# A change to a kernel

A Trainium2 kernel in raw Bass. Each change is traced through the code before it is run; then its result is given, and at the end why.

## The inputs

From the reference program:

~~~python
D_MODEL = 1024
BATCH = 1
SEQ = 128
DEPTH = 1
DEC_BATCH = 1
DEC_SEQ = 1024
PAST_LEN = 128
GRID_W = 64
GLA_HEADS = 4
GLA_KEY = D_MODEL // 2
GLA_VAL = D_MODEL
GLA_DK = GLA_KEY // GLA_HEADS
GLA_DV = GLA_VAL // GLA_HEADS
GATE_RANK = 16
GLA_TAU = 16.0
GLA_CHUNK = 64
S5_WIDTH = D_MODEL
S5_GROUP = 16
S5_GROUPS = S5_WIDTH // S5_GROUP
S5_STATE = 64
S5_CHUNK = 128
LRU_WIDTH = 3 * D_MODEL // 2
LRU_BLOCK = 128
LRU_BLOCKS = LRU_WIDTH // LRU_BLOCK
LRU_CONV = 4
LRU_C = 8.0
MLP_HIDDEN = 4 * D_MODEL
ALPHA = (2.0 * DEPTH) ** 0.25
BETA = (8.0 * DEPTH) ** -0.25
IN_WIDTHS = (GLA_KEY, GLA_KEY, GLA_VAL, GLA_VAL, 2 * GATE_RANK, S5_WIDTH, LRU_WIDTH, LRU_WIDTH, 3 * D_MODEL)
IN_COLS = sum(IN_WIDTHS)
kernel_name = "hybrid_gla_s5_rglru_flow_step"
F32 = jnp.float32
~~~

The reference program's inputs, by name, type and shape:

~~~text
x_prompt: float32 [1, 128, 1024]
x_sample: float32 [1, 1024, 1024]
state_gla: float32 [1, 1, 2, 4, 128, 256]
state_s5_re: float32 [1, 1, 2, 64, 64]
state_s5_im: float32 [1, 1, 2, 64, 64]
state_lru: float32 [1, 1, 2, 1536]
c: float32 [1, 1024]
c_ctx: float32 [1024]
w_ada: float32 [1, 1024, 6144]
b_ada: float32 [1, 6144]
w_in: float32 [1, 1024, 10272]
gla_w_gate: float32 [1, 2, 16, 512]
gla_b_gate: float32 [1, 2, 512]
gla_norm_g: float32 [1, 1024]
s5_lam_re: float32 [1, 2, 64, 64]
s5_lam_im: float32 [1, 2, 64, 64]
s5_log_step: float32 [1, 2, 64]
s5_b_re: float32 [1, 64, 64, 16]
s5_b_im: float32 [1, 64, 64, 16]
s5_c_re: float32 [1, 64, 16, 64]
s5_c_im: float32 [1, 64, 16, 64]
s5_d: float32 [1, 1024]
s5_w_glu: float32 [1, 1024, 1024]
lru_conv_w: float32 [1, 4, 1536]
lru_conv_b: float32 [1, 1536]
lru_w_a: float32 [1, 2, 12, 128, 128]
lru_b_a: float32 [1, 2, 1536]
lru_w_i: float32 [1, 2, 12, 128, 128]
lru_b_i: float32 [1, 2, 1536]
lru_lam: float32 [1, 2, 1536]
w_br_gla: float32 [1, 1024, 1024]
w_br_s5: float32 [1, 1024, 1024]
w_br_lru: float32 [1, 1536, 1024]
w_out: float32 [1, 1024, 1024]
ln1_g: float32 [1, 1024]
ln1_b: float32 [1, 1024]
ln2_g: float32 [1, 1024]
ln2_b: float32 [1, 1024]
w_mlp_in: float32 [1, 1024, 4096]
w_mlp_out: float32 [1, 4096, 1024]
~~~

## The kernel

This version passes the check below. Parts that the changes do not touch are left out, as marked.

~~~python
from contextlib import ExitStack
import numpy as np
import concourse.bass as bass
from concourse import mybir
F32 = mybir.dt.float32
F32R = mybir.dt.float32r
I32 = mybir.dt.int32
ALU = mybir.AluOpType
ACT = mybir.ActivationFunctionType
P = 128
D = 1024
KD = D // P
TC = 128
# ... lines 14 to 16 left out
BW = T // NB
# ... lines 18 to 26 left out
GCH = 64
NPAIR = T // P
LBLK = 12
CONV = 4
LRU_C = 8.0
NMOD1 = 3 * KD
NMOD2 = NMOD1 + KD
LXW = T + 6
LXC = 2
LXS = TC + 5
# ... lines 37 to 42 left out
NCH = T // SCH
# ... lines 44 to 48 left out
UW = 1024
# ... lines 50 to 53 left out
    def __init__(self, eng, sem, i=0, per=0):
        self.eng, self.sem, self.base, self.per, self.n = eng, sem, i * per, per, 0
# ... lines 56 to 75 left out
        self.nc, self.ctx, self.dram = nc, ctx, dram
        self.zero = ctx.enter_context(nc.sbuf_tensor("zero", [P, 1], F32))[:, 0:1]
        self.psum = ctx.enter_context(nc.psum_tensor("bank", [P, 8 * 512], F32))
        self.bank = [self.psum[:, i * 512:(i + 1) * 512] for i in range(8)]
        self.stage, self.sems = 1, []
    def sem(self, name):
        self.sems.append(self.nc.alloc_semaphore(name=f"stage{self.stage}_{name}"))
        return self.sems[-1]
# ... lines 84 to 87 left out
class Stream:
    def __init__(self, core, ctx, name, raw_width=UW):
        nc = core.nc
        self.core = core
        self.memory = ctx.enter_context(nc.sbuf_tensor(f"{name}_raw", [P, 2 * raw_width], F32))
        self.raw = [self.memory[:, s * raw_width:s * raw_width + UW] for s in range(2)]
        self.hi = [ctx.enter_context(nc.sbuf_tensor(f"{name}_hi{s}", [P, UW], F32R)) for s in range(2)]
        self.lo = [ctx.enter_context(nc.sbuf_tensor(f"{name}_lo{s}", [P, UW], F32R)) for s in range(2)]
# ... lines 96 to 99 left out
        self.bank_free = [core.sem(f"{name}_bank_free{s}") for s in range(2)]
    def prime(self, sync):
        sync.sem_inc(self.split_done, 2)
        sync.sem_inc(self.proj_done, PROJ0)
        sync.sem_inc(self.bank_free[0], 3)
        sync.sem_inc(self.bank_free[1], 3)
    def load(self, sync, u, par, src, width=UW):
        sync.wait_ge(self.split_done, u + 1)
        sync.dma_start(self.raw[par][:, 0:width], src).then_inc(self.raw_in[par], 16)
    def split(self, pool, u, par, q, groups_before, width=UW, used=None):
# ... lines 110 to 120 left out
    def project(self, pe, u, par, q, rhi, rlo, set_=None, nk=KD, k0=0, wait_split=True, start=True, stop=True,
# ... lines 122 to 125 left out
        for b in range(NB):
            if start:
                sem, base = free or (self.bank_free[set_], 3 * q)
# ... lines 129 to 131 left out
            for k in range(nk):
                w = slice((k0 + k) * P, (k0 + k + 1) * P)
                for n, (wt, r) in enumerate(((self.hi, rhi), (self.hi, rlo), (self.lo, rhi))):
                    mm = pe.matmul(out, wt[par][:, w], r[:, k, cols],
                                   start=(start and k == 0 and n == 0), stop=(stop and k == nk - 1 and n == 2))
            mm.then_inc(self.proj_done, 1)
def modulate(core, hhi, hlo, mod, csilu):
    nc, dram = core.nc, core.dram
    with ExitStack() as ctx:
        ctx.callback(core.end_stage)
        def sb(name, shape, dt=F32):
            return ctx.enter_context(nc.sbuf_tensor(name, shape, dt))
        def sem(name):
            return core.sem(name)
        NSLOT = 8
        NADA = NMOD1
        ada = [sb(f"ada{s}", [P, UW]) for s in range(NSLOT)]
# ... lines 149 to 151 left out
        bada = sb("bada", [P, 6 * KD])
        pos_r = sb("pos_r", [P, KD // 2, ROWS])
        pos_c = sb("pos_c", [P, KD // 2, GRID_W])
        small_in, x_in, silu_done, mod_mm, pos_done = (
            sem(n) for n in ("small_in", "x_in", "silu_done", "mod_mm", "pos_done"))
        ada_in = [sem(f"ada_in{s}") for s in range(NSLOT)]
        dve_step, h_done, hi_done, lo_done = (
            sem(n) for n in ("dve_step", "h_done", "hi_done", "lo_done"))
        with nc.Block() as block:
            @block.sync
            def _(sync):
                sync.dma_start(cvec[:], dram["cvec"]).then_inc(small_in, 16)
                sync.dma_start(bada[:], dram["bada"]).then_inc(small_in, 16)
                sync.dma_start(pos_r[:], dram["pos_r"]).then_inc(small_in, 16)
                sync.dma_start(pos_c[:], dram["pos_c"]).then_inc(small_in, 16)
                for m in range(NADA):
                    if m == NSLOT:
                        sync.dma_start(x[:], dram["x_t"].rearrange("k p t -> p k t")).then_inc(x_in, 16)
                    if m >= NSLOT:
                        sync.wait_ge(mod_mm, m - NSLOT + 1)
                    sync.dma_start(ada[m % NSLOT][:], dram["w_ada"][m]).then_inc(ada_in[m % NSLOT], 16)
            @block.gpsimd
            def _(pool):
                pool.memset(core.zero, 0.0)
            @block.tensor
            def _(pe):
                pe.wait_ge(silu_done, 1)
                for m in range(NADA):
                    pe.wait_ge(ada_in[m % NSLOT], 16 * (m // NSLOT + 1))
                    for k in range(KD):
                        mm = pe.matmul(core.bank[m // (2 * KD)][:, 2 * m:2 * m + 2], ada[m % NSLOT][:, k * P:(k + 1) * P],
                                       csilu[:, k, :], start=(k == 0), stop=(k == KD - 1))
                    mm.then_inc(mod_mm, 1)
            @block.scalar
            def _(act):
                act.wait_ge(small_in, 64)
                act.activation(csilu[:], cvec[:], ACT.Silu).then_inc(silu_done, 1)
                for k in range(KD):
                    act.wait_ge(h_done, k + 1)
                    act.activation(hhi[:, k, :], h[k % 2][:], ACT.Copy).then_inc(hi_done, 1)
            @block.vector
            def _(dve):
                step = Chain(dve, dve_step)
                dve.wait_ge(small_in, 64)
                dve.wait_ge(x_in, 16)
                for k in range(KD):
                    xs = x[:, k, TC:].rearrange("p (r c) -> p r c", c=GRID_W)
                    dve.tensor_tensor(xs, xs, grid_table(pos_r, pos_c, k), ALU.add).then_inc(pos_done, 1)
                def take(bank, lo, hi):
                    dve.wait_ge(mod_mm, hi)
                    step(dve.tensor_tensor(
                        mod[:, lo:hi, :], core.bank[bank][:, 2 * lo:2 * hi].rearrange("p (m c) -> p m c", c=2),
                        bada[:, lo:hi].unsqueeze(2).to_broadcast([P, hi - lo, 2]), ALU.add))
                take(0, 0, 2 * KD)
                step(dve.tensor_scalar(mod[:, KD:2 * KD, :], mod[:, KD:2 * KD, :], 1.0, None, ALU.add))
                dve.wait_ge(pos_done, KD)
                for k in range(KD + 1):
                    if k < KD:
                        if k >= 2:
                            dve.wait_ge(lo_done, k - 1)
                        for c, cols in ((0, slice(0, TC)), (1, slice(TC, T))):
                            ins = dve.tensor_scalar(h[k % 2][:, cols], x[:, k, cols], mod[:, KD + k, c:c + 1],
                                                    mod[:, k, c:c + 1], ALU.mult, ALU.add)
                        ins.then_inc(h_done, 1)
                    if k:
                        dve.wait_ge(hi_done, k)
                        dve.tensor_tensor(hlo[:, k - 1, :], h[(k - 1) % 2][:], hhi[:, k - 1, :].bitcast(F32),
                                          ALU.subtract).then_inc(lo_done, 1)
                take(1, 2 * KD, NADA)
def lru(core, hhi, hlo, mod, csilu):
    nc, dram = core.nc, core.dram
    with ExitStack() as ctx:
        ctx.callback(core.end_stage)
        def sb(name, shape, dt=F32):
            return ctx.enter_context(nc.sbuf_tensor(name, shape, dt))
        def sem(name):
            return core.sem(name)
        S = Stream(core, ctx, "lru")
        lw_raw = sb("lw_raw", [P, 4 * P])
        lw_hi = sb("lw_hi", [P, 4 * P], F32R)
# ... lines 232 to 239 stand in the diff
        z = sb("lru_z", [P, LBLK, 2])
        s1 = sb("lru_s1", [P, LBLK, 2])
        s2 = sb("lru_s2", [P, LBLK, 2])
        acc = sb("lru_acc", [P, LBLK, 2])
        tiny = sb("lru_tiny", [P, 1])
        lx = sb("lx", [P, LXW])
        ly = [sb(f"ly{s}", [P, T]) for s in range(2)]
        xc = [sb(f"xc{s}", [P, XCW]) for s in range(2)]
        xc_hi = sb("xc_hi", [P, T], F32R)
        xc_lo = sb("xc_lo", [P, T], F32R)
        rt = [sb(f"rt{d}", [P, T]) for d in range(2)]
        it = [sb(f"it{d}", [P, T]) for d in range(2)]
        at = [sb(f"at{d}", [P, T]) for d in range(2)]
        ht = [sb(f"ht{d}", [P, T]) for d in range(2)]
        y = sb("lru_y", [P, T])
        fin = sb("lru_fin", [P, 2, LBLK])
        (params_in, head_s, front_s, tail_s, act_s, lw_in, lw_hi_done, lw_done, conv_done, xh_done, xl_done,
         lru_mm, lbank_free, s_done, f_done, b_done, dir_done, y_done, y_out, fin_out, zero_done, z_done, c_done) = (
            sem(n) for n in (
                "params_in", "head_s", "front_s", "tail_s", "act_s", "lw_in", "lw_hi_done", "lw_done",
                "conv_done", "xh_done", "xl_done", "lru_mm", "lbank_free", "s_done", "f_done", "b_done", "dir_done", "y_done",
                "y_out", "fin_out", "zero_done", "z_done", "c_done"))
        with nc.Block() as block:
            @block.sync
            def _(sync):
# ... lines 265 to 271 stand in the diff
                def loads(i):
                    if not isinstance(i, int):
                        S.load(sync, 2 * i, 0, dram["lru_units"][bass.ds(2 * i, 1)].rearrange("a p n -> (a p) n"))
# ... lines 275 to 286 stand in the diff
            @block.gpsimd
            def _(pool):
                pool.memset(lx[:], 0.0).then_inc(zero_done, 1)
                pool.memset(tiny[:], 1e-30).then_inc(zero_done, 1)
                with pool.Fori(0, LBLK) as i:
                    for j in range(2):
                        S.split(pool, 2 * i + j, j, i, 3 * (2 * i + j) - 3)
                    pool.wait_ge(lw_in, 16 * i + 16)
                    pool.wait_ge(lru_mm, 12 * i + 2)
                    pool.tensor_tensor(lw_hi[:], lw_raw[:], core.zero.to_broadcast([P, 4 * P]),
                                       ALU.add).then_inc(lw_hi_done, 1)
                    pool.wait_ge(lw_hi_done, i + 1)
                    pool.tensor_tensor(lw_lo[:], lw_raw[:], lw_hi[:].bitcast(F32),
                                       ALU.subtract).then_inc(lw_done, 1)
            @block.tensor
            def _(pe):
# ... lines 303 to 308 stand in the diff
                        w = slice((g // NB) * P, (g // NB + 1) * P)
                        cols = slice(g % NB * BW, (g % NB + 1) * BW)
                        pe.wait_ge(lbank_free, 12 * i + g + 1)
                        out = core.bank[6 + g % 2][:, 0:BW]
# ... lines 313 to 327 stand in the diff
                act.sem_inc(b_done, 2)
                act.sem_inc(dir_done, 2)
                act.wait_ge(params_in, 16)
                lam = params[:, :, PC_C:PC_C + 2]
                st = Chain(act, act_s)
                st(act.activation(z[:], lam, ACT.Abs))
                act.activation(z[:], z[:], ACT.Exp, scale=-1.0).then_inc(z_done, 1)
                HEAD, PER = 1, 6
                def front_x(i):
                    proj = 6 * i + PROJ0
                    act.wait_ge(conv_done, i + 1)
                    act.wait_ge(S.proj_done, proj + 1)
                    act.activation(lx[:, LXC:LXC + TC], core.bank[0][:, 0:TC], ACT.Copy)
                    act.activation(lx[:, LXS:LXS + BW - TC], core.bank[0][:, TC:BW], ACT.Copy).then_inc(S.bank_free[0], 1)
                    for b in (1, 2):
                        act.wait_ge(S.proj_done, proj + b + 1)
                        c0 = LXS + b * BW - TC
                        act.activation(lx[:, c0:c0 + BW], core.bank[b][:, 0:BW], ACT.Copy).then_inc(S.bank_free[0], 1)
                def front_y(i, par):
                    proj = 6 * i + PROJ0
                    if not isinstance(i, int) or i:
                        act.wait_ge(y_done, i)
                    for b in range(NB):
                        act.wait_ge(S.proj_done, proj + 3 + b + 1)
                        act.activation(ly[par][:, b * BW:(b + 1) * BW], core.bank[3 + b][:, 0:BW],
                                       ACT.Gelu_apprx_tanh).then_inc(S.bank_free[1], 1)
                        if b == 0:
                            act.wait_ge(conv_done, i + 2)
                            act.wait_ge(lru_mm, 12 * i + 2)
                            act.activation(xc_hi[:, 0:TC], xc[par][:, 0:TC], ACT.Copy)
                            act.activation(xc_hi[:, TC:T], xc[par][:, XCS:XCS + TS], ACT.Copy).then_inc(xh_done, 1)
                def tail(i, par, last=False):
                    st = Chain(act, act_s, i, PER)
                    st.base = st.base + HEAD
                    prm = prms[par]
                    for g in range(12):
                        q = g // NB
                        d = q // 2
                        if g % 6 == 0:
                            act.wait_ge(b_done, 2 * i + d + 1)
                        elif g % 6 == 3:
                            act.wait_ge(dir_done, 2 * i + d + 1)
                        dst = rt[d] if q % 2 == 0 else it[d]
                        col = (PC_BA if q % 2 == 0 else PC_BI) + d
                        act.wait_ge(lru_mm, 12 * i + g + 3)
                        act.activation(dst[:, g % NB * BW:(g % NB + 1) * BW], core.bank[6 + g % 2][:, 0:BW],
                                       ACT.Sigmoid, bias=prm[:, col:col + 1]).then_inc(lbank_free, 1)
                    act.wait_ge(lbank_free, 12 * i + 14)
                    act.wait_ge(y_done, i + 1)
                    act.dma_start(dram["y_lru"][bass.ds(i, 1)].rearrange("a p n -> (a p) n"), y[:]).then_inc(y_out, 16)
                    for d in range(2):
                        st(act.activation(at[d][:], rt[d][:], ACT.Exp, scale=prm[:, PC_NEG + d:PC_NEG + d + 1]))
                        st(act.activation(ht[d][:], rt[d][:], ACT.Exp, scale=prm[:, PC_NEG2 + d:PC_NEG2 + d + 1]))
                    for d in range(2):
                        st(act.activation(rt[d][:], rt[d][:], ACT.Tanh, scale=prm[:, PC_C + d:PC_C + d + 1]))
                    if not last:
                        front_x(i + 1)
                    for d in range(2):
                        act.wait_ge(s_done, 2 * i + d + 1)
                        act.activation(rt[d][:], ht[d][:], ACT.Sqrt, bias=tiny[:, 0:1]).then_inc(f_done, 1)
                    st.end()
                    if not last:
                        front_y(i + 1, 1 - par)
                act.wait_ge(zero_done, 2)
                act.wait_ge(c_done, 1)
                front_x(0)
                front_y(0, 0)
                with act.Fori(0, LBLK // 2 - 1) as ii:
                    for r in range(2):
# ... lines 397 to 405 stand in the diff
            @block.vector
            def _(dve):
                st = Chain(dve, head_s)
                dve.wait_ge(z_done, 1)
                dve.wait_ge(params_in, 16)
                lam = params[:, :, PC_C:PC_C + 2]
                st(dve.tensor_scalar(s1[:], z[:], 2.0, None, ALU.add))
                st(dve.reciprocal(s1[:], s1[:]))
                st(dve.tensor_tensor(s1[:], s1[:], z[:], ALU.mult))
                st(dve.tensor_tensor(s2[:], s1[:], s1[:], ALU.mult))
                st(dve.tensor_scalar(acc[:], s2[:], 1.0 / 17, 1.0 / 15, ALU.mult, ALU.add))
                for n in (13, 11, 9, 7, 5, 3, 1):
                    st(dve.tensor_tensor(acc[:], acc[:], s2[:], ALU.mult))
                    st(dve.tensor_scalar(acc[:], acc[:], 1.0 / n, None, ALU.add))
                st(dve.scalar_tensor_tensor(acc[:], acc[:], 2.0, s1[:], ALU.mult, ALU.mult))
                st(dve.tensor_scalar(s2[:], lam, -1.0, 0.0, ALU.mult, ALU.max))
                st(dve.tensor_tensor(acc[:], acc[:], s2[:], ALU.add))
                st(dve.tensor_scalar(lam, acc[:], LRU_C, None, ALU.mult))
                st(dve.tensor_scalar(params[:, :, PC_NEG:PC_NEG + 2], acc[:], -LRU_C, None, ALU.mult))
                st(dve.tensor_scalar(params[:, :, PC_NEG2:PC_NEG2 + 2], acc[:], -2 * LRU_C, None, ALU.mult))
                dve.sem_inc(c_done, 1)
                st(dve.memset(y[:], 0.0))
                dve.sem_inc(y_done, 1)
                dve.sem_inc(conv_done, 1)
                dve.wait_ge(zero_done, 2)
                FRONT, TAIL = 4, 13
                def convolve(i, par):
                    st = Chain(dve, front_s, i, FRONT)
                    prm, x = prms[par], xc[par]
                    st(dve.tensor_copy(prm[:], params[:, bass.ds(i, 1), :].rearrange("p a n -> p (a n)")))
                    dve.wait_ge(S.bank_free[0], 3 * i + 6)
                    st(dve.tensor_scalar(x[:], lx[:, 0:XCW], prm[:, PC_W:PC_W + 1], prm[:, PC_B:PC_B + 1],
                                         ALU.mult, ALU.add))
                    for n in (1, 2, 3):
                        ins = dve.scalar_tensor_tensor(x[:], lx[:, n:n + XCW], prm[:, PC_W + n:PC_W + n + 1], x[:],
                                                       ALU.mult, ALU.add)
                        if n < 3:
                            st(ins)
                    ins.then_inc(conv_done, 1)
                    st.end()
                def low_part(i, par):
                    dve.wait_ge(xh_done, i + 1)
                    dve.tensor_tensor(xc_lo[:, 0:TC], xc[par][:, 0:TC], xc_hi[:, 0:TC].bitcast(F32), ALU.subtract)
                    dve.tensor_tensor(xc_lo[:, TC:T], xc[par][:, XCS:XCS + TS], xc_hi[:, TC:T].bitcast(F32),
                                      ALU.subtract).then_inc(xl_done, 1)
                def tail(i, par, last=False):
                    prm = prms[par]
                    for d in range(2):
                        dve.wait_ge(act_s, 6 * i + d + 5 + 1)
                        ins = dve.scalar_tensor_tensor(ht[d][:], ht[d][:], 1.0, rt[d][:], ALU.add, ALU.mult)
                        ins.then_inc(s_done, 1)
                    if not last:
                        convolve(i + 1, 1 - par)
                    st = Chain(dve, tail_s, i, TAIL)
                    for d in range(2):
                        dve.wait_ge(f_done, 2 * i + d + 1)
                        st(dve.tensor_tensor(it[d][:], it[d][:], rt[d][:], ALU.mult))
                        dve.sem_inc(b_done, 1)
                        st(dve.tensor_tensor(it[d][:, 0:TC], it[d][:, 0:TC], xc[par][:, 0:TC], ALU.mult))
                        st(dve.tensor_tensor(it[d][:, TC:T], it[d][:, TC:T], xc[par][:, XCS:XCS + TS], ALU.mult))
                        if d == 0 and not last:
                            low_part(i + 1, 1 - par)
                        for lo, hi, init in ((0, TC, 0.0), (TC, T, prm[:, PC_H0 + d:PC_H0 + d + 1])):
                            a, b, o = (v[d][:, lo:hi] for v in (at, it, ht))
                            if d:
                                a, b, o = rev(a), rev(b), rev(o)
                            st(dve.tensor_tensor_scan(o, a, b, init, ALU.mult, ALU.add))
                        dve.sem_inc(dir_done, 1)
                    for d, at_t in ((0, TC - 1), (1, 0)):
                        st(dve.tensor_copy(fin[:, d, bass.ds(i, 1)], ht[d][:, at_t:at_t + 1]))
                    dve.wait_ge(y_out, 16 * i + 16)
                    st(dve.tensor_tensor(y[:], ht[0][:], ht[1][:], ALU.add))
                    dve.wait_ge(S.bank_free[1], 3 * i + 6)
                    dve.tensor_tensor(y[:], y[:], ly[par][:], ALU.mult).then_inc(y_done, 1)
                    dve.wait_ge(y_done, i + 2)
                    st.end()
                convolve(0, 0)
                low_part(0, 0)
                with dve.Fori(0, LBLK // 2 - 1) as ii:
                    for r in range(2):
                        tail(2 * ii + r, r)
                tail(LBLK - 2, 0)
                tail(LBLK - 1, 1, True)
                dve.wait_ge(bada_in, 16)
                dve.wait_ge(mod_done, 1)
                late = mod[:, NMOD1:6 * KD, :]
                dve.tensor_tensor(late, late, bada[:, NMOD1:6 * KD].unsqueeze(2).to_broadcast([P, 6 * KD - NMOD1, 2]),
                                  ALU.add).then_inc(mod_done, 1)
                dve.wait_ge(mod_done, 2)
                dve.tensor_scalar(mod[:, 4 * KD:5 * KD, :], mod[:, 4 * KD:5 * KD, :], 1.0, None, ALU.add)
def gla(core, hhi, hlo):
    nc, dram = core.nc, core.dram
    with ExitStack() as ctx:
        ctx.callback(core.end_stage)
        def sb(name, shape, dt=F32):
            return ctx.enter_context(nc.sbuf_tensor(name, shape, dt))
        def sem(name):
            return core.sem(name)
        S = Stream(core, ctx, "gla")
# ... lines 505 to 557 left out
        with nc.Block() as block:
            @block.sync
            def _(sync):
# ... lines 561 to 566 left out
                with sync.Fori(0, HEADS) as h:
                    for j in range(UPH):
                        u, par, _ = unit(h, j)
                        S.load(sync, u, par, dram["gla_units"][bass.ds(u, 1)].rearrange("a p n -> (a p) n"))
                        if j == 1:
                            sync.wait_ge(y_done, h + 1)
                            sync.dma_start(dram["y_gla"][bass.ds(2 * h, 2)].rearrange("a p n -> p a n"), o[:]).then_inc(y_out, 16)
                            for d in range(2):
                                sync.dma_start(cached[d][:], dram["state_gla"][bass.ds(HEADS * d + h, 1)]
                                               .rearrange("a p n -> (a p) n")).then_inc(state_in, 16)
                    for d in range(2):
                        sync.wait_ge(final_done, 2 * h + d + 1)
                        sync.dma_start(dram["new_gla"][bass.ds(HEADS * d + h, 1)].rearrange("a p n -> (a p) n"),
# ... lines 580 to 586 left out
            def _(pool):
# ... lines 588 to 593 left out
                with pool.Fori(0, HEADS) as h:
# ... lines 595 to 598 left out
            def _(pe):
                pe.wait_ge(const_done, 6)
                S.project(pe, 0, 0, 0, hhi, hlo)
                with pe.Fori(0, HEADS) as h:
                    pe.wait_ge(head_ready, h + 1)
                    pe.wait_ge(S.bank_free[0], 9 * h + 6)
# ... lines 605 to 613 left out
                    pe.wait_ge(S.bank_free[1], 9 * h + 9)
                    pe.wait_ge(S.bank_free[0], 9 * h + 12)
                    pe.wait_ge(gated, 2 * h + 2)
                    pe.wait_ge(lg_free, 6 * h + 8)
                    for n in range(NPAIR):
# ... lines 619 to 621 left out
                        for c, src in enumerate((v[:, 0, cols], v[:, 1, cols], ke[0][:, cols], ke[1][:, cols])):
                            mm = pe.transpose(out[:, c * P:(c + 1) * P], src, ident[:])
                        mm.then_inc(tp_mm, 1)
                    def scores(s):
                        d, n = STEPS[s]
                        cols = slice(n * P, (n + 1) * P)
                        if s < 2:
                            pe.wait_ge(S.bank_free[1], 9 * h + 12)
                            pe.wait_ge(S.bank_free[0], 9 * h + 15)
# ... lines 631 to 634 left out
                        for c in range(2):
# ... lines 636 to 639 left out
                            mm = pe.matmul(update(s, c),
                                           tok[rows, n, DV + d * DK:DV + (d + 1) * DK], tok[rows, n, 0:DV],
                                           start=True, stop=True)
                        mm.then_inc(sc_mm, 1)
                    scores(0)
                    for s, (d, n) in enumerate(STEPS):
# ... lines 646 to 652 left out
                        for vt in range(2):
# ... lines 654 to 656 left out
                            mm = pe.matmul(out, tok[:, n, vc], probs[d][s % 2][:], start=True, stop=not inter)
                            for c in inter:
                                half = c if d == 0 else 1 - c
                                t0 = n * P + half * GCH
                                mm = pe.matmul(out[:, half * GCH:(half + 1) * GCH], start_state(s, c)[:, vc],
                                               qd[d][:, t0:t0 + GCH], start=False, stop=(c == inter[-1]))
                        mm.then_inc(o_mm, 1)
# ... lines 664 to 674 left out
            def _(act):
# ... lines 676 to 680 left out
                for b in range(NB):
                    act.wait_ge(S.proj_done, PROJ0 + b + 1)
                    act.activation(glr[:, b * BW:(b + 1) * BW], core.bank[b][:, 0:BW], ACT.Copy).then_inc(S.bank_free[0], 1)
                PER = 6
                with act.Fori(0, HEADS) as h:
                    st = Chain(act, act_s, h, PER)
                    def evac(j, dst, func, scale=1.0):
                        u, par, _ = unit(h, j)
                        for b in range(NB):
                            act.wait_ge(S.proj_done, 3 * u + b + 1 + PROJ0)
                            act.activation(dst[:, b * BW:(b + 1) * BW], core.bank[3 * par + b][:, 0:BW], func,
                                           scale=scale).then_inc(S.bank_free[par], 1)
# ... lines 693 to 702 left out
                    evac(0, q, ACT.Copy, DK ** -0.5)
                    evac(1, k, ACT.Copy)
# ... lines 705 to 708 left out
                    evac(2, v[:, 0, :], ACT.Copy)
                    evac(3, v[:, 1, :], ACT.Copy)
                    evac(4, r[:, 0, :], ACT.Silu)
                    evac(5, r[:, 1, :], ACT.Silu)
                    for n in range(NPAIR):
                        act.wait_ge(tp_mm, NPAIR * h + n + 1)
                        act.activation(tok[:, n, :], core.bank[6 + n % 2][:, :], ACT.Copy).then_inc(tp_free, 1)
# ... lines 716 to 725 left out
            def _(dve):
# ... lines 727 to 735 left out
                with dve.Fori(0, HEADS) as h:
                    st = Chain(dve, dve_s, h, PER)
                    st.base = st.base + head
                    st(dve.tensor_copy(prm[:], params[:, bass.ds(h, 1), :].rearrange("p a n -> p (a n)")))
                    dve.tensor_copy(wg[0:64, :], wgate[0:64, bass.ds(h, 1), :].rearrange("p a n -> p (a n)")).then_inc(head_ready, 1)
# ... lines 741 to 747 left out
                    dve.wait_ge(S.bank_free[1], 9 * h + 6)
                    dve.wait_ge(S.bank_free[0], 9 * h + 9)
# ... lines 750 to 819 left out
LAGS = SCH + 1
KW = (LAGS + 1) * S5I
def s5_and_gates(core, hhi, hlo):
    nc, dram = core.nc, core.dram
    with ExitStack() as ctx:
        ctx.callback(core.end_stage)
        def sb(name, shape, dt=F32):
            return ctx.enter_context(nc.sbuf_tensor(name, shape, dt))
        def sem(name):
            return core.sem(name)
# ... lines 830 to 836 left out
        S = Stream(core, ctx, "s5")
# ... lines 838 to 849 left out
        with ExitStack() as early:
            def tmp_sb(name, shape):
                return early.enter_context(nc.sbuf_tensor(name, shape, F32))
# ... lines 853 to 914 left out
        with nc.Block() as block:
# ... lines 916 to 1006 left out
            def _(pool):
                st = Chain(pool, pool_s)
                def split(u):
                    S.split(pool, u, u % 2, u // 2, None, UW, (band_done, 3 * u))
# ... lines 1011 to 1050 left out
            def _(pe):
                def band(n):
# ... lines 1053 to 1060 left out
                    for k in range(KD):
                        w = slice(k * P, (k + 1) * P)
                        for x, (wts, r) in enumerate(((S.hi, hhi), (S.hi, hlo), (S.lo, hhi))):
                            mm = pe.matmul(out, wts[par][:, w], r[:, k, cols],
                                           start=(k == 0 and x == 0), stop=(k == KD - 1 and x == 2))
                    mm.then_inc(band_done, 1)
# ... lines 1067 to 1070 left out
                def transposes(n):
                    pe.wait_ge(wt_done, n + 1)
                    for x in range(2):
                        out = item(t_item(n, x))
                        for y in range(4):
                            g, c = 2 * x + y // 2, y % 2
                            mm = pe.transpose(out[:, y * P:(y + 1) * P], wt[c][:, g * P:(g + 1) * P], ident[:])
                        mm.then_inc(item_done, 1)
                def inputs(n):
# ... lines 1080 to 1083 left out
                    for g in range(G4):
                        o0 = (g % 2) * NCH
                        for c in range(2):
                            out = core.bank[4 + 2 * c + g // 2]
                            pe.matmul(out[H1, o0:o0 + NCH], win[:, 2 * g + c, H1], ub[n % 3][:, g, :], start=True, stop=True)
                            mm = pe.matmul(out[H2, o0:o0 + NCH], win[:, 2 * g + c, H2], ub[n % 3][:, g, ::-1],
                                           start=True, stop=True)
                    mm.then_inc(w_done, 1)
                def lag_blocks(n):
# ... lines 1093 to 1098 left out
                    for x in range(2):
                        out = item(k_item(n, x))
                        for g in (2 * x, 2 * x + 1):
# ... lines 1102 to 1109 left out
                            mm = pe.matmul(lag0, ident[:, part:part + S5I], skip[:, tile, :], start=False, stop=True)
                        mm.then_inc(item_done, 1)
                def outputs(n):
# ... lines 1113 to 1116 left out
                    for x in range(2):
                        bk = item(y_item(n, x))
                        for g in (2 * x, 2 * x + 1):
                            out = bk[:, (g % 2) * NCH:(g % 2 + 1) * NCH]
                            pe.matmul(out, wias[par][:, g, :], ub[n % 3][:, g, :], start=True, stop=False)
                            for c in range(2):
                                mm = pe.matmul(out, cav[c][:, g, 1:LAGS, :].rearrange("p a i -> p (a i)"),
                                               hn[par][:, c, g, 1:NCH + 1], start=False, stop=(c == 1))
                        mm.then_inc(item_done, 1)
# ... lines 1126 to 1146 left out
            def _(act):
# ... lines 1148 to 1155 left out
                def evac_u(n):
# ... lines 1157 to 1161 left out
                    act.activation(up[u % 2][:, :, b * nb:(b + 1) * nb],
                                   core.bank[n % 2][:, 0:BW].rearrange("p (c s) -> p s c", s=SCH),
                                   ACT.Copy).then_inc(band_free, 1)
# ... lines 1165 to 1179 left out
                def evac_t(n):
                    for x in range(2):
                        k = t_item(n, x)
                        act.wait_ge(item_done, k + 1)
                        act.activation(win[:, 4 * x:4 * x + 4, :], core.bank[2 + k % 2][:, :].rearrange("p (a m) -> p a m", a=4),
                                       ACT.Copy).then_inc(item_free, 1)
                def evac_k(n):
                    if n >= 2:
                        act.wait_ge(kd_out, 48 * (n - 1))
                    for x in range(2):
# ... lines 1190 to 1192 left out
                        act.activation(kst[n % 2][:, 2 * x:2 * x + 2, 0:LAGS * S5I], src[:, :, 0:LAGS * S5I], ACT.Copy)
                        act.activation(kst[n % 2][0:S5I, 2 * x:2 * x + 2, LAGS * S5I:KW], src[0:S5I, :, LAGS * S5I:KW],
                                       ACT.Copy).then_inc(item_free, 1)
# ... lines 1196 to 1204 left out
                def decay(n):
                    if n:
                        act.wait_ge(scan_done, n)
                    for g in range(G4):
                        ins = act.activation(coef[:, g, :], mask[:], ACT.Copy, scale=m8[:, n * G4 + g:n * G4 + g + 1])
                    ins.then_inc(coef_done, 1)
                def b_blocks(n):
                    gs = slice(n * G4, (n + 1) * G4)
                    for c in range(2):
                        act.activation(bblk[n % 2][c][H1, :, 0:S5I], bb[c][H1, gs, :], ACT.Copy)
                        ins = act.activation(bblk[n % 2][c][H2, :, S5I:2 * S5I], bb[c][H2, gs, :], ACT.Copy)
# ... lines 1216 to 1425 left out
def merge(core, mod, x1, xsum):
    nc, dram = core.nc, core.dram
    with ExitStack() as ctx:
        ctx.callback(core.end_stage)
        def sb(name, shape, dt=F32):
            return ctx.enter_context(nc.sbuf_tensor(name, shape, dt))
        def sem(name):
            return core.sem(name)
# ... lines 1434 to 1440 left out
        S = Stream(core, ctx, "mrg")
        yhi = sb("yhi", [P, LBLK, T], F32R)
        ylo = sb("ylo", [P, LBLK, T], F32R)
# ... lines 1444 to 1469 left out
        def fill_act(act, n, src=None, slot=None, f=None):
# ... lines 1471 to 1483 left out
            act.activation(dst, src, ACT.Copy).then_inc(hi_f, 1)
# ... lines 1485 to 1493 left out
        with nc.Block() as block:
            @block.sync
            def _(sync):
                S.prime(sync)
                sync.sem_inc(used, USED0)
                with sync.Fori(0, 4) as i:
                    for j in range(2):
                        S.load(sync, 2 * i + j, j, dram["w_glu"][bass.ds(2 * i + j, 1)].rearrange("a p n -> (a p) n"))
                sync.dma_start(pos_r[:], dram["pos_r"]).then_inc(pos_in, 16)
                sync.dma_start(pos_c[:], dram["pos_c"]).then_inc(pos_in, 16)
                def tile_of(src, idx, q, par, mixed=None):
                    if mixed is None:
                        sync.wait_ge(S.bank_free[par], 3 * q + 3)
                    else:
                        sync.wait_ge(mix_done, mixed)
                    sync.dma_start(gt[par][:], dram[src][bass.ds(idx, 1)].rearrange("a p n -> (a p) n")).then_inc(gt_in[par], 16)
                def lru_units(m):
                    w = dram["w_br_lru"][bass.ds(m, 1)].rearrange("a p n -> (a p) n")
                    S.load(sync, UNIT[LRU] + 2 * m, 0, w[:, 0:UW])
                    S.load(sync, UNIT[LRU] + 2 * m + 1, 1, w[:, UW:UW + 4 * P], 4 * P)
# ... lines 1514 to 1519 left out
                with sync.Fori(1, 4) as i:
# ... lines 1521 to 1523 left out
                for ph, w, src, t0 in ((GLA_, "w_br_gla", "gates", 0), (S5_, "w_br_s5", "gates", KD), (OUT, "w_out", "x_t", 0)):
                    with sync.Fori(0, 4) as i:
                        for j in range(2):
                            S.load(sync, UNIT[ph] + 2 * i + j, j, dram[w][bass.ds(2 * i + j, 1)].rearrange("a p n -> (a p) n"))
                            tile_of(src, t0 + 2 * i + j, 4 * ph + i, j, None if ph != OUT else 2 * i + j + 1)
            @block.gpsimd
            def _(pool):
                def split(u, par, q, used_at, width=UW):
                    S.split(pool, u, par, q, None, width, (used, used_at + USED0))
                with pool.Fori(0, 4) as i:
                    for j in range(2):
                        split(2 * i + j, j, i, 16 * i + 8 * j - 8)
                with pool.Fori(0, 4) as i:
# ... lines 1537 to 1540 left out
                for ph in (GLA_, S5_, OUT):
                    with pool.Fori(0, 4) as i:
# ... lines 1543 to 1546 left out
            def _(pe):
                def tile_product(ph, i, j):
                    order = ORDER[ph]
                    pe.wait_ge(S.bank_free[j], 12 * ph + 3 * i + 3)
                    for k, slot in enumerate(order):
# ... lines 1552 to 1558 left out
                        for b in range(NB):
# ... lines 1560 to 1562 left out
                            for n, (wt, r) in enumerate(((S.hi, yhi), (S.hi, ylo), (S.lo, yhi))):
                                mm = pe.matmul(out, wt[par][:, w], r[:, slot, cols], start=(k == 0 and n == 0),
                                               stop=(k == len(order) - 1 and n == 2))
                        mm.then_inc(used, 1)
                for ph in range(5):
                    with pe.Fori(0, 4) as i:
# ... lines 1569 to 1571 left out
            def _(act):
# ... lines 1573 to 1585 left out
                for m in range(KD):
# ... lines 1587 to 1591 left out
                    for b in range(NB):
                        act.activation(gt[m % 2][:, b * BW:(b + 1) * BW], core.bank[3 * (m % 2) + b][:, 0:BW],
                                       ACT.Sigmoid).then_inc(S.bank_free[m % 2], 1)
# ... lines 1595 to 1607 left out
                for m in range(KD):
# ... lines 1609 to 1612 left out
                    for b in range(NB):
# ... lines 1614 to 1616 left out
                        c0 = TC if b == 0 else b * BW
                        act.activation(mt[:, c0:(b + 1) * BW], bk[:, c0 - b * BW:BW], ACT.Identity,
                                       scale=mod[:, 2 * KD + m, 1:2]).then_inc(S.bank_free[m % 2], 1)
            @block.vector
            def _(dve):
# ... lines 1622 to 1625 left out
                for m in range(KD):
                    dve.wait_ge(S.bank_free[m % 2], 3 * (m // 2) + 6)
# ... lines 1628 to 1636 left out
                def gated(ph, m):
# ... lines 1638 to 1641 left out
                    for b in range(NB):
                        cols = slice(b * BW, (b + 1) * BW)
                        bk, dst, g = core.bank[3 * par + b][:, 0:BW], x1[:, m, cols], gt[par][:, cols]
                        if ph == LRU:
                            ins = dve.tensor_tensor(dst, bk, g, ALU.mult)
                            ins.then_inc(S.bank_free[par], 1)
                        else:
                            st(dve.tensor_tensor(g, bk, g, ALU.mult))
                            dve.tensor_tensor(dst, dst, g, ALU.add).then_inc(S.bank_free[par], 1)
                    dve.wait_ge(S.bank_free[par], 3 * (4 * ph + m // 2) + 6)
# ... lines 1652 to 1677 left out
                for m in range(KD):
# ... lines 1679 to 1682 left out
                    dve.wait_ge(S.bank_free[par], 3 * (4 * OUT + m // 2) + 6)
# ... lines 1684 to 1690 left out
def layer_norm(core, x, xsum, gain, bias, name, store=None):
    nc, dram = core.nc, core.dram
    with ExitStack() as ctx:
        ctx.callback(core.end_stage)
        def sb(n, shape, dt=F32):
            return ctx.enter_context(nc.sbuf_tensor(f"{name}_{n}", shape, dt))
        def sem(n):
            return core.sem(f"{name}_{n}")
# ... lines 1699 to 1763 left out
def mlp(core, mod, x1, xsum):
    nc, dram = core.nc, core.dram
    with ExitStack() as ctx:
        ctx.callback(core.end_stage)
        def sb(name, shape, dt=F32):
            return ctx.enter_context(nc.sbuf_tensor(name, shape, dt))
        def sem(name):
            return core.sem(name)
        UG = 2 * HG
        GPG = NB * (HG + KD)
        S = Stream(core, ctx, "mlp")
# ... lines 1775 to 1786 left out
        with nc.Block() as block:
            @block.sync
            def _(sync):
# ... lines 1790 to 1793 left out
                with sync.Fori(0, NHG) as i:
                    for j in range(UG):
                        u = UG * i + j
                        S.load(sync, u, j % 2, dram["mlp_units"][bass.ds(u, 1)].rearrange("a p n -> (a p) n"))
            @block.gpsimd
            def _(pool):
                with pool.Fori(0, NHG) as i:
# ... lines 1801 to 1804 left out
            def _(pe):
                with pe.Fori(0, NHG) as i:
                    for j in range(HG):
                        free = (out_free[j], NB * KD // 2 * i) if j < 2 else (S.bank_free[j % 2], 3 + NB * HG // 2 * i)
# ... lines 1809 to 1813 left out
                        for k in range(KD):
                            pe.wait_ge(lo_done, k + 1)
                            w = slice(k * P, (k + 1) * P)
                            for b in range(NB):
                                for n, (wt, r) in enumerate(((S.hi, hhi), (S.hi, hlo), (S.lo, hhi))):
                                    mm = pe.matmul(core.bank[b][:, 0:BW], wt[0][:, w], r[:, k, b * BW:(b + 1) * BW],
                                                   start=(k == 0 and n == 0), stop=(k == KD - 1 and n == 2))
                                if k == KD - 1:
                                    mm.then_inc(S.proj_done, 1)
                    for j in range(HG, UG):
                        pe.wait_ge(S.split_done, UG * i + j + 3)
                        for e in range(2):
                            m = 2 * (j - HG) + e
                            if m < 2:
                                pe.wait_ge(S.bank_free[e], 3 + NB * HG // 2 * (i + 1))
                            else:
                                pe.wait_ge(out_free[e], NB * KD // 2 * i + NB * (m // 2) + NB)
                            for k in range(HG):
# ... lines 1832 to 1834 left out
                                for b in range(NB):
                                    out = core.bank[3 * e + b][:, 0:BW]
                                    cols = slice(b * BW, (b + 1) * BW)
                                    for n, (wt, r) in enumerate(((S.hi, ahi), (S.hi, alo), (S.lo, ahi))):
                                        mm = pe.matmul(out, wt[j % 2][:, w], r[:, k, cols], start=(k == 0 and n == 0),
                                                       stop=(k == HG - 1 and n == 2))
                                    if k == HG - 1:
                                        mm.then_inc(S.proj_done, 1)
            @block.scalar
            def _(act):
                for k in range(KD):
                    act.wait_ge(h_done, k + 1)
                    act.activation(hhi[:, k, :], rl[k % 2][:], ACT.Copy).then_inc(hi_done, 1)
                act.wait_ge(lo_done, KD)
                with act.Fori(0, NHG) as i:
                    for j in range(HG):
                        for b in range(NB):
# ... lines 1852 to 1854 left out
                            act.activation(rl[j % 2][:, cols], core.bank[3 * (j % 2) + b][:, 0:BW], ACT.Relu).then_inc(S.bank_free[j % 2], 1)
                            act.wait_ge(S.bank_free[j % 2], 3 + NB * (HG // 2 * i + j // 2) + b + 1)
                            act.activation(ahi[:, j, cols], rl[j % 2][:, cols], ACT.Square).then_inc(ahi_done, 1)
            @block.vector
            def _(dve):
# ... lines 1860 to 1875 left out
                with dve.Fori(0, NHG) as i:
# ... lines 1877 to 1888 left out
                    for m in range(KD):
                        par = m % 2
                        for b in range(NB):
                            bk = core.bank[3 * par + b]
                            dve.wait_ge(S.proj_done, GPG * i + NB * HG + NB * m + b + 1 + PROJ0)
                            c0 = b * BW
                            if b == 0:
                                dve.scalar_tensor_tensor(x1[:, m, 0:TC], bk[:, 0:TC], mod[:, 5 * KD + m, 0:1], x1[:, m, 0:TC],
                                                         ALU.mult, ALU.add)
                                c0 = TC
                            dve.scalar_tensor_tensor(x1[:, m, c0:(b + 1) * BW], bk[:, c0 - b * BW:BW],
                                                     mod[:, 5 * KD + m, 1:2], x1[:, m, c0:(b + 1) * BW],
# ... lines 1901 to 1907 left out
def build(nc, dram):
    with ExitStack() as ctx:
        core = Core(nc, ctx, dram)
        mod = ctx.enter_context(nc.sbuf_tensor("mod", [P, 6 * KD, 2], F32))
        csilu = ctx.enter_context(nc.sbuf_tensor("csilu", [P, KD, 2], F32))
        with ExitStack() as hctx:
            hhi = hctx.enter_context(nc.sbuf_tensor("hhi", [P, KD, T], F32R))
            hlo = hctx.enter_context(nc.sbuf_tensor("hlo", [P, KD, T], F32R))
            modulate(core, hhi, hlo, mod, csilu)
            lru(core, hhi, hlo, mod, csilu)
# ... lines 1918 to 1940 left out
def layout(a):
# ... lines 1942 to 1949 left out
    out["w_ada"] = units(f["w_ada"][0], slice(None))
# ... lines 1951 to 1953 left out
    out["lru_units"] = np.stack([ulx, uly], axis=1).reshape(2 * LBLK, P, UW)
    wa, wi = f["lru_w_a"][0], f["lru_w_i"][0]
    out["lru_w"] = np.ascontiguousarray(np.stack([wa[0], wi[0], wa[1], wi[1]], axis=1).transpose(0, 2, 1, 3)).reshape(LBLK, P, 4 * P)
    def rows(m):
        return m.reshape(-1, LBLK, P)
# ... lines 1959 to 1984 left out
    order = [LBLK - HG + k for k in range(HG)] + list(range(LBLK - HG))
    w = f["w_br_lru"][0].reshape(LBLK, P, D)[order].reshape(LBLK * P, D)
# ... lines 1987 to 1994 left out
    win = units(f["w_mlp_in"][0], slice(None)).reshape(NHG, HG, P, UW)
    wout = f["w_mlp_out"][0].reshape(NHG, HG, P, KD, P).transpose(0, 3, 2, 1, 4).reshape(NHG, KD // 2, 2, P, HG * P)
    wout = wout.transpose(0, 1, 3, 2, 4).reshape(NHG, HG, P, UW)
    out["mlp_units"] = np.concatenate([win, wout], axis=1).reshape(NHG * 2 * HG, P, UW)
    out["state_gla"] = f["state_gla"][0, 0].reshape(2 * HEADS, DK, DV)
    return out
SCRATCH = {"gates": (3 * KD, P, T), "y_lru": (LBLK + 1, P, T), "y_gla": (KD + 2, P, T), "y_s5": (KD, P, T),
           "u_d": (D, SCH, NCH), "y_d": (D, SCH, NCH),
           "s5_tab": (NBT, P, 2, G4, NCH), "kd": (GROUPS, S5I, 2 * SCH - 1, S5I)}
OUTPUTS = {"new_lru": (P, 2, LBLK), "new_gla": (2 * HEADS, DK, DV), "new_s5": (P, 2, GROUPS), "y": (KD, P, T)}
def kernel(**inputs):
# ... lines 2006 to 2008 left out
    arrays, dram = {}, {}
    for name, a in layout(inputs).items():
        arrays[f"in_{name}"] = a
        dram[name] = nc.dram_tensor(f"in_{name}", a.shape, mybir.dt.from_np(a.dtype), kind="ExternalInput").ap()
    for name, shape in SCRATCH.items():
        dram[name] = nc.dram_tensor(f"mid_{name}", shape, F32, kind="Internal").ap()
    for name, shape in OUTPUTS.items():
        dram[name] = nc.dram_tensor(f"out_{name}", shape, F32, kind="ExternalOutput").ap()
# ... lines 2017 to 2020 left out
    return (y[None, 0:TC], y[None, TC:], got["out_new_gla"].reshape(1, 1, 2, HEADS, DK, DV),
            np.ascontiguousarray(s5[0]), np.ascontiguousarray(s5[1]),
            np.ascontiguousarray(got["out_new_lru"].transpose(1, 2, 0)).reshape(1, 1, 2, LBLK * P))
~~~

## The check

Each version is built for the chip and then run in the instruction-level simulator with its race detector on. The run must end, and the outputs must be finite and agree with the reference within bounds. A version can fail by a data race, a semaphore race, a deadlock, NaN or inf, wrong values, a read of memory that it has not written, or a refusal by the build. The simulator fills memory that was never written with NaN and refuses most reads of bytes that still belong to an earlier tile.

## Change 1, to the kernel above

~~~diff
--- before.py
+++ after.py
@@ -232,8 +232,8 @@
         lw_lo = sb("lw_lo", [P, 4 * P], F32R)
         params = sb("lru_params", [P, LBLK, NPC])
         prms = [sb(f"lru_prm{s}", [P, NPC]) for s in range(2)]
-        ada = [sb(f"lru_ada{s}", [P, UW]) for s in range(4)]
-        ada_in = [sem(f"lru_ada_in{s}") for s in range(4)]
+        ada = [sb(f"lru_ada{s}", [P, UW]) for s in range(2)]
+        ada_in = [sem(f"lru_ada_in{s}") for s in range(2)]
         ada_used = sem("lru_ada_used")
         bada = sb("lru_bada", [P, 6 * KD])
         bada_in, mod_done = sem("bada_in"), sem("mod_done")
@@ -265,7 +265,7 @@
                 S.prime(sync)
                 sync.sem_inc(lw_done, 1)
                 sync.sem_inc(lru_mm, 2)
-                sync.sem_inc(ada_used, 4)
+                sync.sem_inc(ada_used, 2)
                 S.load(sync, 0, 0, dram["lru_units"][0])
                 sync.dma_start(params[:, :, 0:PC_NEG], dram["lru_params"]).then_inc(params_in, 16)
                 sync.dma_start(bada[:], dram["bada"]).then_inc(bada_in, 16)
@@ -275,12 +275,13 @@
                     sync.wait_ge(lw_done, i + 1)
                     sync.dma_start(lw_raw[:], dram["lru_w"][bass.ds(i, 1)].rearrange("a p n -> (a p) n")).then_inc(lw_in, 16)
                     S.load(sync, 2 * i + 1, 1, dram["lru_units"][bass.ds(2 * i + 1, 1)].rearrange("a p n -> (a p) n"))
+                    for a in range(2):
+                        sync.wait_ge(ada_used, 2 * i + a + 1)
+                        sync.dma_start(ada[a][:], dram["w_ada"][bass.ds(NMOD1 + 2 * i + a, 1)]
+                                       .rearrange("a p n -> (a p) n")).then_inc(ada_in[a], 16)
                 loads(0)
                 with sync.Fori(1, LBLK) as i:
                     loads(i)
-                for a in range(6 * KD - NMOD1):
-                    sync.wait_ge(ada_used, a + 1)
-                    sync.dma_start(ada[a % 4][:], dram["w_ada"][NMOD1 + a]).then_inc(ada_in[a % 4], 16)
                 sync.wait_ge(y_done, LBLK + 1)
                 sync.dma_start(dram["new_lru"], fin[:]).then_inc(fin_out, 16)
                 sync.wait_ge(fin_out, 16)
@@ -303,6 +304,14 @@
                 def products(i):
                     for j in range(2):
                         S.project(pe, 2 * i + j, j, i, hhi, hlo)
+                    pe.wait_ge(lbank_free, 12 * i + 1)
+                    for a in range(2):
+                        pe.wait_ge(ada_in[a], 16 * i + 16)
+                        c0 = BW + 2 * (2 * i + a)
+                        for k in range(KD):
+                            mm = pe.matmul(core.bank[6][:, c0:c0 + 2], ada[a][:, k * P:(k + 1) * P], csilu[:, k, :],
+                                           start=(k == 0), stop=(k == KD - 1))
+                        mm.then_inc(ada_used, 1)
                     pe.wait_ge(lw_done, i + 2)
                     pe.wait_ge(xl_done, i + 1)
                     for g in range(12):
@@ -313,15 +322,8 @@
                         pe.matmul(out, lw_hi[:, w], xc_hi[:, cols], start=True, stop=False)
                         pe.matmul(out, lw_hi[:, w], xc_lo[:, cols], start=False, stop=False)
                         pe.matmul(out, lw_lo[:, w], xc_hi[:, cols], start=False, stop=True).then_inc(lru_mm, 1)
-                with pe.Fori(0, LBLK) as i:
+                for i in range(LBLK):
                     products(i)
-                pe.wait_ge(S.bank_free[0], 3 * LBLK + 3)
-                for a in range(6 * KD - NMOD1):
-                    pe.wait_ge(ada_in[a % 4], 16 * (a // 4 + 1))
-                    for k in range(KD):
-                        mm = pe.matmul(core.bank[0][:, 2 * a:2 * a + 2], ada[a % 4][:, k * P:(k + 1) * P],
-                                       csilu[:, k, :], start=(k == 0), stop=(k == KD - 1))
-                    mm.then_inc(ada_used, 1)
             @block.scalar
             def _(act):
                 act.sem_inc(lbank_free, 2)
@@ -397,9 +399,9 @@
                         tail(2 * ii + r, r)
                 tail(LBLK - 2, 0)
                 tail(LBLK - 1, 1, True)
-                act.wait_ge(ada_used, 6 * KD - NMOD1 + 4)
+                act.wait_ge(ada_used, 2 * LBLK + 2)
                 act.activation(mod[:, NMOD1:6 * KD, :],
-                               core.bank[0][:, 0:2 * (6 * KD - NMOD1)].rearrange("p (m c) -> p m c", c=2), ACT.Copy).then_inc(mod_done, 1)
+                               core.bank[6][:, BW:BW + 2 * (6 * KD - NMOD1)].rearrange("p (m c) -> p m c", c=2), ACT.Copy).then_inc(mod_done, 1)
                 act.wait_ge(y_done, LBLK + 1)
                 act.dma_start(dram["y_lru"][LBLK], y[:]).then_inc(y_out, 16)
                 act.wait_ge(y_out, 16 * LBLK + 16)
~~~

### Trace

1. The diff, hunk by hunk.
- Allocation: `ada` and `ada_in` go from 4 to 2.
- Sync priming: `ada_used` gets 2 instead of 4.
- `loads(i)`: two `w_ada` loads per trip, indices `NMOD1 + 2 * i + a`, waits `2 * i + a + 1`; the 24-trip tail loop is removed.
- PE `products`: two ada groups per trip into `core.bank[6]` from column `BW`, between the projections and the gate products.
- PE loop: `pe.Fori` becomes Python `range`; the tail block on bank 0 goes, with its waits on `S.bank_free[0]` and `ada_in`.
- ACT: the wait constant and the source of the copy into `mod` change.

2. Constants and columns. `KD` = 8, so `NMOD1` = 24 and `6 * KD` = 48; 24 late chunks equal `2 * LBLK`. `TC` = 128 plus the 1024 image columns gives T = 1152, and the `3 * par + b` bank addressing shows NB = 3, so `BW` = 384. Do the new columns fit a bank? `c0 = BW + 2 * (2 * i + a)` gives 384 and 386 at i = 0, 404 and 406 at i = 5, 428 and 430 at i = 11. The last column is 431, below 512. The gates write `core.bank[6 + g % 2][:, 0:BW]`, columns 0 to 383. The ranges are disjoint, and each group stays in one bank.

3. Chunk mapping. Trip i, slot a loads chunk 24 + 2i + a and writes the pair at 384 + 2(2i + a). ACT views columns 384 to 431 as `(m c)` with c = 2 and copies to `mod[:, 24:48]`. Entry m receives chunk 24 + m, as DVE's `bada[:, NMOD1:6 * KD]` expects.

4. Accumulation bits. Does a `start=True` damage another group in bank 6? The Trainium skill's PSUM page says the first matmul of a group clears the written bits over the bank and the touched quadrants, but leaves data in place. A loss needs two open groups. PE runs ada groups of eight matmuls to `stop` before the next; each gate group is three consecutive matmuls. None interleave, so a later gate only clears bits over finished ada columns, whose data stays readable. `modulate` also needs that property, writing 16 started groups in bank 0 before `take(0, 0, 2 * KD)` reads them. No partial sum is lost.

5. Bank collision between PE and ACT. ACT evacuates even gates from bank 6; could the ada matmul run during such a read? `act.sem_inc(lbank_free, 2)` primes 2, and the evacuation of gate g in trip i brings the count to 12i + g + 3. The last bank 6 read of trip i - 1 is g = 10, giving 12(i - 1) + 13 = 12i + 1. The new line waits exactly `12 * i + 1`. At i = 0 it needs 1, met by the prime; at i = 1 it needs 13, after g = 10; at i = 11 it needs 133, after g = 10 of trip 10. Gate 11 may still be under evacuation, but that is bank 7. Next, the trip's own g = 0 evacuation waits `lru_mm` at 12i + 3, produced by a matmul behind the ada groups on PE; the TensorE page states that matmuls start and complete in program order. Both directions are closed.

6. Slot reuse. PE's ada completion for (i, a) brings `ada_used` to 2 + 2i + a + 1. The load for (i, a) waits 2i + a + 1, which is the completion of (i - 1, a). For i = 0 the waits are 1 and 2, from sync's own prime; for i = 1 they are 3 and 4; for i = 11 they are 23 and 24. Only one DMA per slot semaphore is in flight, so `ada_in[a]` reaching `16 * i + 16` means all its data landed: 16 at i = 0, 192 at i = 11. The only incrementers after the prime are PE matmuls in order, so no wait has competing sources.

7. Can the wait inside `loads` close a cycle? Sync holds unit 2(i + 1) behind the ada load of trip i, which needs ada of trip i - 1 done. That PE work needs units 2i - 2 and 2i - 1, already issued, the ada data of i - 1, issued right after them, and `lbank_free` 12i - 11, meaning gate 10 of trip i - 2. ACT's tail(i - 2) performs that; its gates need lw and `xc` of trip i - 2, and its preceding `front_x` and `front_y` stop at trip i - 2. DVE's `b_done` and `dir_done` waits there concern earlier directions. All belong to earlier trips than the held load. For i = 1: ada(0) needs only primed `lbank_free`, units 0 and 1 and ada loads 0. For i = 11: it needs gates of trip 9, needing no unit past 19. No cycle.

8. On PE, does the earlier `lbank_free` wait block something that feeds it? It follows the projections of i, and ACT evacuates trip i - 1 gates before `front_x(i)`. Those gates were issued earlier on PE. The later `lw_done` and `xl_done` waits still precede the gates; pool's lw split for i needs `lru_mm` 12i + 2, all gates of i - 1, also already issued. The order is safe.

9. Unrolling. `i` is now an int in `S.project`, `wait_ge` and the column slices. `gla` already calls `S.project(pe, 0, 0, 0, hhi, hlo)` with ints. The `project` waits in lines 122 to 131 are left out, but their arguments have the same values as in the loop. In sync, `NMOD1 + 2 * i + a` under a loop variable has the form of `t0 + 2 * i + j`, which `tile_of` passes to `bass.ds`; at i = 0 it is a plain int, as for `lru_w`.

10. Operands. The ada groups use fp32 stationary and moving operands, as in the removed block, and output [128, 2] fp32 to PSUM. `csilu` is written in `modulate`. SBUF use shrinks by two [128, 1024] fp32 buffers.

11. Final read. ACT waits `ada_used` for `2 * LBLK + 2` = 26; prime 2 plus 24 gives 26. It is reached after `tail(LBLK - 1, 1, True)`, whose g = 11 waited `lru_mm` 146 = 2 + 144, so every gate write to bank 6 is also complete. All 48 columns were written. `mod_done` and DVE's following adds are unchanged. The dropped `S.bank_free[0]` wait guarded only bank 0, which no late product writes now.

12. Weighing. The riskiest access is the ada write into bank 6 beside ACT's evacuation, closed by `pe.wait_ge(lbank_free, 12 * i + 1)`. The new sync wait closes by trip order, and counts and columns agree. A pass is expected.

Verdict before the run: it passes the check (chance of passing: 92 in 100).

### Result

The version passed the check. It also gave the right result on a Trainium2 chip.

## Why change 1 passed

A near version failed with a data race:

~~~text
PsumBankConflict: PSUM bank conflict (core 0): PE WRITE(bank) and the earlier Activation READ(bank) both use PSUM bank 6, partitions 0-31, and nothing orders them: the earlier instruction is Activation instruction #31 and engine PE is only synchronized with Activation instructions through #30.
Prior Instruction I-3284 : ACT Activation wait:S[stage2_lru_mm]>=R[Activation_tmp_3281] out=[dt.float32@it1_set+384:[[1152, 128], [1, 384]]] in=[dt.float32@bank_set+3072:[[4096, 128], [1, 384]], dt.float32@lru_prm0_set+8:[[17, 128], [1, 1]], 1, 0] func=ActivationFunctionType.Sigmoid  update:S[stage2_lbank_free]++1
[cut]
~~~

From that version to this one:

~~~diff
--- before.py
+++ after.py
@@ -305,4 +305,5 @@
                     for j in range(2):
                         S.project(pe, 2 * i + j, j, i, hhi, hlo)
+                    pe.wait_ge(lbank_free, 12 * i + 1)
                     for a in range(2):
                         pe.wait_ge(ada_in[a], 16 * i + 16)
~~~

The riskiest place is the new ada product. It writes `core.bank[6][:, c0:c0 + 2]` while ACT may still be evacuating the previous trip's gates from bank 6. Columns 384 to 431 lie clear of the gates' columns 0 to 383, but that does not help. The deciding rule, in the Trainium skill's PSUM page and in the message, is that two engines must not be unordered on one bank and partition quadrant.

The line that keeps it right is `pe.wait_ge(lbank_free, 12 * i + 1)`. With the prime of 2, the evacuation of gate g in trip i raises the count to 12i + g + 3. Gate 10 of trip i - 1, the last on bank 6, therefore gives exactly 12i + 1.

The near version lacks only this line. Its message names a Sigmoid reading `bank_set+3072` (6 * 512, bank 6) into `it1_set+384`. That is d = 1, the second column block, so g = 10. PE knew ACT only through #30, consistent with gate 11's wait for 12i + 12, which the evacuation of gate 9 meets. The PE write is likely the first ada matmul of the next trip.

Gate 0 already waits the same value, `12 * i + g + 1`, but it stands after the ada group. In the kernel before the change that wait was enough, because the late products used bank 0 after the loop.

The trace in hindsight. Step 5 decided it: its count, gate 10 of trip i - 1 at 12i + 1 (13 at i = 1, 133 at i = 11), is exactly what the near version's message shows to be missing. Step 4's reasoning that finished ada columns survive later `start=True` gates in the same bank is consistent with right results in the simulator and on the chip. The run that ended settles the cycle question of steps 7 and 8 for this build. Step 9 rested on the left-out waits in `project`, which it said. Steps 7 and 8 also lean on the left-out body of `split`. The message confirms step 2's T = 1152 and BW = 384. The near version on a chip: not run.

To carry over. When a product moves into spare columns of a PSUM bank that another engine still evacuates, check that a wait before its first matmul covers the last earlier read of that bank; disjoint columns, or the same wait placed after it, order nothing.
